# A change to a kernel

A Trainium2 kernel in Tile for eight cores. Each change is traced through the code before it is run; then its result is given, and at the end why.

## The inputs

From the reference program:

~~~python
D_MODEL = 1024
BATCH = 1
SEQ = 2048
DEPTH = 1
CHUNK = 64
D_MIX = D_MODEL
HEAD_DIM = 64
SB_HEADS = D_MIX // 2 // HEAD_DIM
SB_WIDTH = SB_HEADS * HEAD_DIM
SC_GROUPS = D_MIX // 4 // HEAD_DIM
SC_WIDTH = SC_GROUPS * HEAD_DIM
SG_HEADS = D_MIX // 4 // HEAD_DIM
SG_WIDTH = SG_HEADS * HEAD_DIM
SB_BLOCK = 128
SC_KERNEL = 3
SG_CHUNK = 128
D_FF = 4 * D_MODEL
PROJ_WIDTH = 3 * SB_WIDTH + 3 * SC_WIDTH + 2 * SG_WIDTH
N_MOD = 6
EPS = 1e-6
kernel_name = "hybrid_sb_conv_gmlp_adaln_trunk"
_drawn_inputs = setup_float32
def setup_float32(seed: int = 0) -> dict:
    key = jax.random.key(0)
    ks = jax.random.split(key, 16)
    f32 = jnp.float32
    L = DEPTH
    x = jax.random.normal(ks[0], (BATCH, SEQ, D_MODEL), f32)
    c = jax.random.normal(ks[1], (BATCH, D_MODEL), f32)
    ada_w = jax.random.normal(ks[2], (L, D_MODEL, N_MOD * D_MODEL), f32) * D_MODEL ** -0.5
    ada_b = jax.random.normal(ks[3], (L, N_MOD * D_MODEL), f32) * 0.02
    norm_mix_g = 1.0 + 0.02 * jax.random.normal(ks[4], (L, D_MODEL), f32)
    norm_mlp_g = 1.0 + 0.02 * jax.random.normal(ks[5], (L, D_MODEL), f32)
    w_in = jax.random.normal(ks[6], (L, D_MODEL, PROJ_WIDTH), f32) * D_MODEL ** -0.5
    conv_w = jax.random.normal(ks[7], (L, SC_KERNEL, SC_WIDTH), f32) * SC_KERNEL ** -0.5
    conv_b = jax.random.normal(ks[8], (L, SC_WIDTH), f32) * 0.02
    gmlp_norm_g = 1.0 + 0.02 * jax.random.normal(ks[9], (L, SG_WIDTH), f32)
    spatial_w = jax.random.normal(ks[10], (L, SG_HEADS, SG_CHUNK, SG_CHUNK), f32) * SG_CHUNK ** -0.5
    spatial_b = 1.0 + 0.1 * jax.random.normal(ks[11], (L, SG_HEADS, SG_CHUNK), f32)
    w_out = jax.random.normal(ks[12], (L, D_MIX, D_MODEL), f32) * D_MIX ** -0.5
    mlp_w1 = jax.random.normal(ks[13], (L, D_MODEL, D_FF), f32) * D_MODEL ** -0.5
    mlp_w2 = jax.random.normal(ks[14], (L, D_FF, D_MODEL), f32) * D_FF ** -0.5
    final_norm_g = 1.0 + 0.02 * jax.random.normal(ks[15], (D_MODEL,), f32)
    return {"x": x, "c": c, "ada_w": ada_w, "ada_b": ada_b,
            "norm_mix_g": norm_mix_g, "norm_mlp_g": norm_mlp_g, "w_in": w_in,
            "conv_w": conv_w, "conv_b": conv_b, "gmlp_norm_g": gmlp_norm_g,
            "spatial_w": spatial_w, "spatial_b": spatial_b, "w_out": w_out,
            "mlp_w1": mlp_w1, "mlp_w2": mlp_w2, "final_norm_g": final_norm_g}
def setup_float32(seed=0):
    import zlib
    import numpy as np
    out = dict(_drawn_inputs(seed))
    spreads = {}
    factors = {'norm_mix_g': 3.079,
     'norm_mlp_g': 13.314,
     'conv_b': 38.488,
     'gmlp_norm_g': 60.015,
     'spatial_b': 10.259,
     'final_norm_g': 7.772}
    for name, (base, spread) in spreads.items():
        noise = np.random.default_rng([zlib.crc32(name.encode()), seed]).standard_normal(out[name].shape)
        drawn = base * np.exp(spread * noise) if base else spread * noise
        out[name] = __import__('jax').numpy.asarray(drawn.astype(out[name].dtype))
    for name, factor in factors.items():
        out[name] = (out[name] * factor).astype(out[name].dtype)
    return out
def setup_inputs():
    return {k: jnp.asarray(v).astype(jnp.bfloat16) for k, v in setup_float32(0).items()}
~~~

## The kernel

This version passes the check below. Parts that the changes do not touch are left out, as marked.

~~~python
import ml_dtypes
import numpy as np
import concourse.bass as bass
import concourse.tile as tile
from concourse import mybir
ACT = mybir.ActivationFunctionType
ALU = mybir.AluOpType
BF = mybir.dt.bfloat16
F32 = mybir.dt.float32
ds = bass.ds
EPS = 1e-6
def input_shard_spec():
    return {}
def _nosync(tc, later, earlier):
    tc.add_manual_dep(
        later.ins,
        earlier.ins.name,
        mybir.DependencyInfo(mybir.DependencyClass.NoSync, mybir.DependencyReason.DATA),
        reason="order",
    )
def kernel(tc, ins, outs):
    nc = tc.nc
    out = outs[0]
    pid = nc.sync.partition_id()
    groups = [list(range(8))]
    bf = ml_dtypes.bfloat16
    cst = np.zeros((128, 3, 128), dtype=bf)
# ... lines 28 to 32 left out
    flag = np.ones((8, 1), dtype=np.float32)
    flag[0, 0] = 0.0
    flag_d = nc.inline_tensor(flag, name="flagf")
    sel = np.zeros((8, 4 * 128), dtype=bf)
    for i, r in enumerate((0, 1, 6, 7)):
        sel[r, i * 128:(i + 1) * 128] = 1.0
    sel_d = nc.inline_tensor(sel, name="selbf")
    id8_d = nc.inline_tensor(np.eye(8, dtype=np.float32), name="id8f")
    x_in = ins["x"]
    ada_w = ins["ada_w"]
    with (
        tc.sbuf_pool(name="keep", bufs=1) as keep,
        tc.sbuf_pool(name="work", bufs=2) as work,
# ... lines 46 to 52 stand in the diff
            return keep.tile(shape, dtype, name=name)
        _wk_n = [0]
        def wk(shape, dtype, tag, bufs=2):
            _wk_n[0] += 1
            return work.tile(shape, dtype, name=f"{tag}{_wk_n[0]}", tag=tag, bufs=bufs)
        ph_state = {"marker": None, "ops": []}
        def phase(set_name):
            mk = nc.scalar.preload_act_table_set(set_name)
            for o in ph_state["ops"]:
                _nosync(tc, mk, o)
            if ph_state["marker"] is not None:
                _nosync(tc, mk, ph_state["marker"])
            ph_state["marker"], ph_state["ops"] = mk, []
        def act(*a, **kw):
            i_ = nc.scalar.activation(*a, **kw)
            _nosync(tc, i_, ph_state["marker"])
            ph_state["ops"].append(i_)
            return i_
        LNEXP, SIG, GELU = "natural_log_exp_and_others", "sigmoid_and_others", "gelu_apprx_tanh_and_others"
        phase(LNEXP)
        mod1 = k1([8, 256], F32, "mod1")
        mod2 = k1([8, 512], F32, "mod2")
        rk = keep.tile([128, 8192], BF, name="rk", tag="R")
        recv = rk[:, 0:6144].rearrange("p (r w f) -> p r w f", r=8, w=3)
        mixr = [k1([128, 8, 128], BF, f"mixr{h}") for h in range(2)]
        def slot(tag, shape, dtype, name):
            return keep.tile(shape, dtype, name=name, tag=tag)
        cT = k1([128, 8], BF, "cT")
        nc.sync.dma_start(cT[:], ins["c"][0, :].rearrange("(k p) -> p k", p=128))
        early = slot("E", [128, 8, 1024], BF, "early")
        wa1 = early[:, 0:2, :].rearrange("p a b -> p (a b)").rearrange("p (k n) -> p k n", k=8)
        send = early[0:64, 2:8, :].rearrange("p a b -> p (a b)").rearrange("p (s w f) -> p s w f", s=8, w=3)
        nc.sync.dma_start(
            wa1, ada_w[0, :, ds(pid * 256, 256)].rearrange("(k p) n -> p k n", p=128)
        )
        xt = [k1([128, 1024], BF, f"x{h}") for h in range(2)]
        for h in range(2):
            nc.sync.dma_start(xt[h][:], x_in[0, ds(pid * 128 + 1024 * h, 128), :])
# ... lines 91 to 111 stand in the diff
        def win(k, c0, n):
            if c0 < 1024:
                return w_qk[:, k, c0:c0 + n]
            if c0 < 1536:
                return w_rb[:, k, c0 - 1024:c0 - 1024 + n]
            if c0 < 1792:
                return w_b[:, k, c0 - 1536:c0 - 1536 + n]
            if c0 < 2304:
# ... lines 120 to 126 stand in the diff
        gated.append(nc.sync.dma_start(w_rb[:, :, 512:1024], w_in_src[:, :, 2304:2816]))
        gated.append(nc.sync.dma_start(w_rb[:, :, 1024:1536], w_in_src[:, :, 1792:2304]))
        gated.append(nc.sync.dma_start(w_b[:, :, 0:256], w_in_src[:, :, 1536:1792]))
        flg = k1([128, 1], F32, "flg")
        gated.append(nc.sync.dma_start(flg[:], flag_d[ds(pid, 1), :].partition_broadcast(128)))
        ngB = k1([128, 256], BF, "ngB")
        gated.append(nc.sync.dma_start(ngB[:], ins["gmlp_norm_g"][0:1, :].partition_broadcast(128)))
        spw = k1([128, 4, 128], BF, "spw")
        gated.append(nc.sync.dma_start(spw[:], ins["spatial_w"][0, :, :, :].rearrange("h t s -> t h s")))
        gated2 = []
        selt = k1([8, 512], BF, "selt")
        gated.append(nc.sync.dma_start(selt[:], sel_d[:, :]))
        w2e = slot("W2", [128, 8192], BF, "w2e")
        wa2 = w2e[:, 0:4096].rearrange("p (k n) -> p k n", k=8)
        vTs = w2e[:, 4096:6144].rearrange("p (a b c) -> p a b c", a=2, b=2)
        gated2.append(nc.sync.dma_start(
            wa2, ada_w[0, :, ds(pid * 512 + 2048, 512)].rearrange("(k p) n -> p k n", p=128)
        ))
        ab2 = w2e[0:1, 6144:6656]
        gated2.append(nc.sync.dma_start(ab2, ins["ada_b"][:, ds(pid * 512 + 2048, 512)]))
        w_out = slot("WO", [128, 8, 1024], BF, "w_out")
        w_out_src = ins["w_out"][0, :, :].rearrange("(k p) n -> p k n", p=128)
        w1_src = ins["mlp_w1"][0, :, :].rearrange("(k p) n -> p k n", p=128)
        w2_src = ins["mlp_w2"][0, :, :].rearrange("(k p) n -> p k n", p=128)
        def load(dst, src, pieces=4):
            st = 8 // pieces
            return [nc.sync.dma_start(dst[:, st * j:st * j + st, :], src[:, st * j:st * j + st, :]) for j in range(pieces)]
        w1 = [None] * 4
        w2 = [None] * 4
        gated2 += load(w_out, w_out_src)
        for i in range(2):
            w1[i] = slot(f"W{i}", [128, 8, 1024], BF, f"w1_{i}")
            gated2 += load(w1[i], w1_src[:, :, 1024 * i:1024 * (i + 1)])
        epsb = k1([128, 1], F32, "epsb")
        nc.vector.memset(epsb[:], EPS)
        lnb = k1([128, 1], F32, "lnb")
        nc.vector.memset(lnb[:], 2.0 ** -46)
        nc.gpsimd.memset(recv[64:128], 0.0)
        def sync_dep(later, earlier):
            tc.add_manual_dep(
                later.ins, earlier.ins.name,
                mybir.DependencyInfo(mybir.DependencyClass.Sync, mybir.DependencyReason.DATA), reason="gate",
            )
        with tc.collective(
            replica_groups=groups,
            shared_outs=[mod1[:], mod2[:], rk[:, 0:6144], mixr[0][:], mixr[1][:]],
            sems=5,
        ) as cc:
            sems = cc.sems
            ec = wk([128, 8], F32, "ec", 1)
            act(ec[:], cT[:], ACT.Exp, scale=-1.0)
            nc.vector.tensor_scalar(ec[:], ec[:], 1.0, None, ALU.add)
            rc = wk([128, 8], F32, "rc", 1)
            nc.vector.reciprocal(rc[:], ec[:])
            ca = k1([128, 8], BF, "ca")
            nc.vector.tensor_tensor(ca[:], cT[:], rc[:], ALU.mult)
            pm = ps([1, 256], tag="z", bufs=2)
            for k in range(8):
                nc.tensor.matmul(pm[:], ca[:, k:k + 1], wa1[:, k, :], start=k == 0, stop=k == 7)
            ms1 = wk([1, 256], F32, "m")
            nc.vector.tensor_tensor(ms1[:], pm[:], ab1[:], ALU.add)
            inc = cc.remote_dma_broadcast_einops(mod1[:], ms1[:], remote_sem=sems[0], repeat="R p f -> S (R p) f")
            cc.wait_inc(sems[0], inc, acquire=[mod1[:]])
            pv = ps([128, 32], BF, tag="z", bufs=2)
            nc.tensor.transpose(pv[:], vec[:], ident[0:32, 0:32])
            vT = k1([128, 32], F32, "vT")
            nc.vector.tensor_copy(vT[:], pv[:])
            def rstd_of(src, n, p, scale, junk, after=None):
                ss_ = wk([128, 1], F32, "ss")
                i_ = nc.scalar.activation(junk, src, ACT.Square, accum_out=ss_[0:p])
                if after is not None:
                    _nosync(tc, i_, after)
                lg = wk([128, 1], F32, "lg")
                act(lg[0:p], ss_[0:p], ACT.Ln, bias=epsb[0:p], scale=scale)
                r = wk([128, 1], F32, "rstd", 4)
# ... lines 202 to 221 stand in the diff
                                 start=True, stop=True, is_transpose=True)
            mT = k1([128, 8, 2], F32, "mT")
            gate1 = nc.vector.tensor_copy(mT[:], pt[:].rearrange("p j r -> p r j"))
            for g_ in gated:
                sync_dep(g_, gate1)
            mTf = mT[:].rearrange("p r j -> p (r j)")
            shT = mTf[:, 0:8]
            aT = k1([128, 8], F32, "aT")
            nc.vector.scalar_tensor_tensor(aT[:], mTf[:, 8:16], 1.0, vT[:, 0:8], ALU.add, ALU.mult)
            hT = slot("T4", [128, 8, 260], BF, "hT")
# ... lines 232 to 244 stand in the diff
                    pq = ps2([128, 2, 256])
                    for j in range(2):
                        c0 = which * 512 + (2 * mm + j) * 128
                        for k in range(8):
                            nc.tensor.matmul(
                                pq[:, j, :], win(k, c0, 128),
                                hT[:, k, 0:256],
                                start=k == 0, stop=k == 7,
                            )
                    for half in range(2):
                        dst = send[:, 4 * mm + half:4 * mm + half + 3:2, which, :]
                        src = pq[64 * half:64 * half + 64, :, :]
                        if half:
                            nc.vector.tensor_copy(dst, src)
                        else:
                            nc.scalar.copy(dst, src)
            inc = cc.remote_dma_broadcast_einops(
                recv[0:64].rearrange("p r w f -> p r (w f)"),
                send.rearrange("p s w f -> p s (w f)"),
# ... lines 264 to 269 stand in the diff
            kS = rk[:, 6144:8192].rearrange("p (a b c) -> p a b c", a=2, b=2)
            nc.gpsimd.memset(kS[64:128], 0.0)
            nc.gpsimd.memset(vTs[64:128], 0.0)
            gate2 = None
            ks_ops = []
            for half in range(2):
                for w_, dstt in ((1, kS), (2, vTs)):
                    for par in range(2):
                        src = recv[0:64, :, w_, 128 * half + par:128 * half + 128:2]
                        d_ = dstt[0:64, par, half, :].rearrange("p (r i) -> p r i", r=8)
                        i_ = (nc.vector.tensor_copy if w_ == 1 else nc.gpsimd.tensor_copy)(d_, src)
                        if w_ == 1:
                            ks_ops.append(i_)
                        if gate2 is None:
                            gate2 = i_
            for g_ in gated2:
                sync_dep(g_, gate2)
            def keys(t_, b, par):
                return t_[:, par, b // 4, 128 * (b % 4):128 * (b % 4) + 128]
            spT = k1([128, 4, 128], BF, "spT")
# ... lines 290 to 305 stand in the diff
                        nc.tensor.matmul(t_[:], win(k, c0, 128), hT[:, k, :], start=k == 0, stop=k == 7)
                csb = wk([128, 260], F32, "m")
                nc.scalar.copy(csb[:], pc[:])
                u = wk([128, 2, 130], F32, "m")
                u_op = nc.vector.tensor_tensor(u[:, :, 2:130], phh[:, 0:256].rearrange("p (a b) -> p a b", a=2),
                                        csb[:, 0:256].rearrange("p (a b) -> p a b", a=2), ALU.mult)
                for o_ in ks_ops:
                    _nosync(tc, u_op, o_)
                nc.vector.tensor_tensor(u[:, :, 0:2], phh[:, 256:260].rearrange("p (a b) -> p a b", a=2),
                                        csb[:, 256:260].rearrange("p (a b) -> p a b", a=2), ALU.mult)
                y = wk([128, 2, 128], F32, "yc", 1)
                nc.vector.tensor_scalar(y[:], u[:, :, 2:130], vT[:, 20 + cc_:21 + cc_], vT[:, 22 + cc_:23 + cc_], ALU.mult, ALU.add)
                nc.vector.scalar_tensor_tensor(y[:], u[:, :, 1:129], vT[:, 18 + cc_:19 + cc_], y[:], ALU.mult, ALU.add)
                nc.vector.scalar_tensor_tensor(y[:], u[:, :, 0:128], vT[:, 16 + cc_:17 + cc_], y[:], ALU.mult, ALU.add)
                nc.vector.tensor_tensor(
# ... lines 321 to 436 stand in the diff
            sgT = k1([128, 2, 256], BF, "sgT")
            for h in range(2):
# ... lines 439 to 445 stand in the diff
                sg = wk([128, 256], BF, "sg", 1)
                for hd in range(4):
# ... lines 448 to 466 stand in the diff
            m2T = k1([128, 8, 4], F32, "m2T")
            nc.vector.tensor_copy(m2T[:], pt2[:].rearrange("p j r -> p r j"))
            m2f = m2T[:].rearrange("p r j -> p (r j)")
            sh2 = m2f[:, 8:16]
            a2 = k1([128, 8], F32, "a2")
            nc.vector.scalar_tensor_tensor(a2[:], m2f[:, 16:24], 1.0, vT[:, 8:16], ALU.add, ALU.mult)
            w1[2] = slot("W2", [128, 8, 1024], BF, "w1_2")
            w2[0] = slot("S0", [128, 8, 1024], BF, "w2_0")
            for g_ in load(w1[2], w1_src[:, :, 2048:3072]) + load(w2[0], w2_src[:, 0:8, :]):
                sync_dep(g_, gate3)
            x1 = [late[:, 0:1024], late[:, 1024:2048]]
            hidA = slot("H", [128, 32, 128], BF, "hidA")
            hids = [hidA[:], late[:, 2048:4096].bitcast(BF).rearrange("p (a b) -> p a b", a=32)]
            h2t = slot("T4", [128, 2, 8, 130], BF, "h2t")
# ... lines 481 to 487 stand in the diff
                            lhs = mixr[half][:, 2 * k, :]
                        elif k < 6:
# ... lines 490 to 496 stand in the diff
            def mix_b(half):
                xr = x1[half]
                xm = wk([128, 1024], BF, "xn")
# ... lines 500 to 506 stand in the diff
                    if k % 2:
                        nc.vector.tensor_scalar(h2[:, k, :], p_[:, k], a2[:, k:k + 1], sh2[:, k:k + 1], ALU.mult, ALU.add)
                    else:
                        nc.scalar.activation(h2[:, k, :], p_[:, k], ACT.Identity, bias=sh2[:, k:k + 1], scale=a2[:, k:k + 1])
                return h2
            def mlp1(half, h2, f0, f1, alloc):
                hid = hids[half]
                for f4 in range(f0, f1):
                    ph = alloc([128, 4, 128])
                    for j in range(4):
                        f = 4 * f4 + j
                        for k in range(8):
                            nc.tensor.matmul(ph[:, j, :], w1[f // 8][:, k, 128 * (f % 8):128 * (f % 8) + 128], h2[:, k, :],
                                             start=k == 0, stop=k == 7)
                    rl = wk([128, 4, 128], BF, "rl")
                    nc.scalar.activation(rl[:], ph[:], ACT.Relu)
                    nc.vector.tensor_tensor(hid[:, 4 * f4:4 * f4 + 4, :], rl[:], rl[:], ALU.mult)
            pms = {}
            def mlp2(half, n, f0, f1):
                if f0 == 0:
                    pms[half, n] = ps([128, 512], tag="cP", bufs=2)
                for f in range(f0, f1):
                    nc.tensor.matmul(pms[half, n][:], hids[half][:, f, :], w2[f // 8][:, f % 8, 512 * n:512 * n + 512],
                                     start=f == 0, stop=f == 31)
            def mlp_end(half, n):
                xr = x1[half]
                sl = slice(512 * n, 512 * n + 512)
                tmp = wk([128, 512], F32, "m")
                nc.vector.tensor_tensor(tmp[:], pms[half, n][:], gB[1][:, sl], ALU.mult)
                nc.vector.tensor_tensor(xr[:, sl], xr[:, sl], tmp[:], ALU.add)
# ... lines 537 to 547 stand in the diff
                mlp2(0, n, 0, 8)
            mix_a(1)
            h2b = mix_b(1)
            fgB = slot("GM", [128, 1024], BF, "fgB")
            nc.sync.dma_start(fgB[:], ins["final_norm_g"][:].unsqueeze(0).partition_broadcast(128))
            RB2 = slot("RB", [128, 8, 1536], BF, "rb2")
            w1[3] = RB2[:, :, 0:1024]
            load(w1[3], w1_src[:, :, 3072:4096])
            w2[1] = slot("WO", [128, 8, 1024], BF, "w2_1")
            w2[2] = slot("R", [128, 8, 1024], BF, "w2_2")
            load(w2[2], w2_src[:, 16:24, :])
            load(w2[1], w2_src[:, 8:16, :])
# ... lines 560 to 566 stand in the diff
            w2[3] = slot("W0", [128, 8, 1024], BF, "w2_3")
            load(w2[3], w2_src[:, 24:32, :])
        fos = [wk([128, 1024], BF, "xn") for h in range(2)]
        fins = [slot("W1", [128, 8, 1024], BF, "finA"), slot("W2", [128, 8, 1024], BF, "finB")]
        with tc.collective(replica_groups=groups, shared_outs=[fins[0][:], fins[1][:]], sems=2) as cc:
            for half in range(2):
                if half == 0:
# ... lines 574 to 577 left out
                else:
                    sss = []
                    for n in range(2):
                        mlp2(1, n, 0, 32)
                        sss.append(mlp_end(1, n))
                st = wk([128, 1], F32, "ss")
                nc.vector.tensor_tensor(st[:], sss[0][:], sss[1][:], ALU.add)
                lg = wk([128, 1], F32, "lg")
# ... lines 586 to 590 left out
                inc = cc.remote_dma_broadcast_einops(fins[half][:], fo[:], remote_sem=cc.sems[half], repeat="R p f -> S p R f")
                cc.wait_inc(cc.sems[half], inc, acquire=[fins[half][:]])
# ... lines 593 to 595 left out
~~~

## The check

Each version is built for the chip and then run in the instruction-level simulator with its race detector on. The run must end, and the outputs must be finite and agree with the reference within bounds. A version can fail by a data race, a semaphore race, a deadlock, NaN or inf, wrong values, a read of memory that it has not written, or a refusal by the build. The simulator fills memory that was never written with NaN and refuses most reads of bytes that still belong to an earlier tile. Tile gives a tile its slot at its first write; tiles of one tag take their slots in the order in which the code first writes them, while other ready work may be reordered; a deadlock over slots is found when the kernel is built.

## Change 1, to the kernel above

~~~diff
--- before.py
+++ after.py
@@ -46,7 +46,7 @@
         tc.psum_pool(name="psum", bufs=1) as psum,
     ):
         _ps_n = [0]
-        def ps(shape, dtype=F32, tag="ps", bufs=5):
+        def ps(shape, dtype=F32, tag="ps", bufs=2):
             _ps_n[0] += 1
             return psum.tile(shape, dtype, name=f"{tag}{_ps_n[0]}", tag=tag, bufs=bufs)
         def k1(shape, dtype, name):
@@ -91,21 +91,6 @@
         c_bf = k1([128, 3, 128], BF, "c_bf")
         nc.sync.dma_start(c_bf[:].rearrange("p a b -> p (a b)"), cst_d[:, :])
         ident, tri, comp = c_bf[:, 0, :], c_bf[:, 1, :], c_bf[:, 2, :]
-        ab1 = wk([1, 256], BF, "t_")
-        nc.sync.dma_start(ab1[:], ins["ada_b"][:, ds(pid * 256, 256)])
-        xh = wk([4, 1024], BF, "w")
-        x_pair = x_in[0, :, :].rearrange("(a two) d -> a two d", two=2)
-        nc.sync.dma_start(xh[0:2, :], x_pair[ds((pid * 64 + 1023) & 1023, 1), :, :].rearrange("o two d -> (o two) d"))
-        nc.sync.dma_start(xh[2:4, :], x_in[0, ds(pid * 128 + 1022, 2), :])
-        vec = k1([32, 128], BF, "vec")
-        nc.gpsimd.memset(vec[:], 0.0)
-        nc.sync.dma_start(vec[0:8, :], ins["norm_mix_g"][0, :].rearrange("(k p) -> k p", p=128))
-        nc.sync.dma_start(vec[8:16, :], ins["norm_mlp_g"][0, :].rearrange("(k p) -> k p", p=128))
-        nc.sync.dma_start(vec[16:22, :], ins["conv_w"][0, :, :].rearrange("a (k p) -> (a k) p", p=128))
-        nc.sync.dma_start(vec[22:24, :], ins["conv_b"][0, :].rearrange("(k p) -> k p", p=128))
-        nc.sync.dma_start(vec[24:28, :], ins["spatial_b"][0, :, :])
-        id8 = k1([8, 8], F32, "id8")
-        nc.sync.dma_start(id8[:], id8_d[:, :])
         w_qk = slot("S0", [128, 8, 1024], BF, "w_qk")
         w_rb = slot("RB", [128, 8, 1536], BF, "w_rb")
         w_b = slot("H", [128, 8, 512], BF, "w_b")
@@ -120,7 +105,23 @@
                 return w_rb[:, k, c0 - 1792 + 1024:c0 - 1792 + 1024 + n]
             return w_rb[:, k, c0 - 2304 + 512:c0 - 2304 + 512 + n]
         w_in_src = ins["w_in"][0, :, :].rearrange("(k p) n -> p k n", p=128)
-        nc.sync.dma_start(w_qk[:, :, 0:512], w_in_src[:, :, 0:512])
+        ab1 = wk([1, 256], BF, "t_")
+        nc.sync.dma_start(ab1[:], ins["ada_b"][:, ds(pid * 256, 256)])
+        for j in range(2):
+            nc.sync.dma_start(w_qk[:, 4 * j:4 * j + 4, 0:512], w_in_src[:, 4 * j:4 * j + 4, 0:512])
+        xh = wk([4, 1024], BF, "w")
+        x_pair = x_in[0, :, :].rearrange("(a two) d -> a two d", two=2)
+        nc.sync.dma_start(xh[0:2, :], x_pair[ds((pid * 64 + 1023) & 1023, 1), :, :].rearrange("o two d -> (o two) d"))
+        nc.sync.dma_start(xh[2:4, :], x_in[0, ds(pid * 128 + 1022, 2), :])
+        vec = k1([32, 128], BF, "vec")
+        nc.gpsimd.memset(vec[:], 0.0)
+        nc.sync.dma_start(vec[0:8, :], ins["norm_mix_g"][0, :].rearrange("(k p) -> k p", p=128))
+        nc.sync.dma_start(vec[8:16, :], ins["norm_mlp_g"][0, :].rearrange("(k p) -> k p", p=128))
+        nc.sync.dma_start(vec[16:22, :], ins["conv_w"][0, :, :].rearrange("a (k p) -> (a k) p", p=128))
+        nc.sync.dma_start(vec[22:24, :], ins["conv_b"][0, :].rearrange("(k p) -> k p", p=128))
+        nc.sync.dma_start(vec[24:28, :], ins["spatial_b"][0, :, :])
+        id8 = k1([8, 8], F32, "id8")
+        nc.sync.dma_start(id8[:], id8_d[:, :])
         gated = []
         gated.append(nc.sync.dma_start(w_qk[:, :, 512:1024], w_in_src[:, :, 512:1024]))
         gated.append(nc.sync.dma_start(w_rb[:, :, 0:512], w_in_src[:, :, 1024:1536]))
@@ -202,20 +203,28 @@
                 act(r[0:p], lg[0:p], ACT.Exp, scale=-0.5)
                 return r
             xn = [wk([128, 1024], BF, "xn") for h in range(2)]
+            ss2 = wk([128, 2], F32, "ss2", 1)
+            nc.scalar.activation(xn[0][:], xt[0][:], ACT.Square, accum_out=ss2[:, 0:1])
+            nc.vector.tensor_tensor_reduce(
+                out=xn[1][:], in0=xt[1][:], in1=xt[1][:], op0=ALU.mult, op1=ALU.add,
+                scale=1.0, scalar=0.0, accum_out=ss2[:, 1:2],
+            )
+            lg2 = wk([128, 2], F32, "lg2", 1)
+            act(lg2[:], ss2[:], ACT.Ln, bias=epsb[:], scale=1.0 / 1024)
+            r2 = wk([128, 2], F32, "r2", 1)
+            act(r2[:], lg2[:], ACT.Exp, scale=-0.5)
             for h in range(2):
-                r = rstd_of(xt[h][:], 1024, 128, 1.0 / 1024, xn[h][:])
-                nc.vector.tensor_scalar(xn[h][:], xt[h][:], r[:], None, ALU.mult)
+                nc.vector.tensor_scalar(xn[h][:], xt[h][:], r2[:, h:h + 1], None, ALU.mult)
+            pts = []
+            for k in range(8):
+                if k % 3 == 0:
+                    pts.append(ps([128, 3, 256], BF, tag=("ps", "ps", "oP")[k // 3]))
+                pk = pts[-1][:, k % 3]
+                nc.tensor.transpose(pk[:, 0:128], xn[0][:, 128 * k:128 * (k + 1)], ident)
+                nc.tensor.transpose(pk[:, 128:256], xn[1][:, 128 * k:128 * (k + 1)], ident)
             xnh = wk([4, 1024], BF, "w")
             r = rstd_of(xh[:], 1024, 4, 1.0 / 1024, xnh[:])
             nc.vector.tensor_scalar(xnh[:], xh[:], r[0:4], None, ALU.mult)
-            pts = []
-            for k in range(8):
-                if k % 3 == 0:
-                    pts.append(ps([128, 3, 260], BF, bufs=3))
-                pk = pts[-1][:, k % 3]
-                nc.tensor.transpose(pk[:, 0:128], xn[0][:, 128 * k:128 * (k + 1)], ident)
-                nc.tensor.transpose(pk[:, 128:256], xn[1][:, 128 * k:128 * (k + 1)], ident)
-                nc.tensor.transpose(pk[:, 256:260], xnh[0:4, 128 * k:128 * (k + 1)], ident[0:4, 0:4])
             pt = ps([128, 2, 8], F32, tag="cP", bufs=2)
             for j in range(2):
                 nc.tensor.matmul(pt[:, j, :], mod1[:, 128 * j:128 * (j + 1)], id8[:],
@@ -232,13 +241,13 @@
             for k in range(8):
                 pk = pts[k // 3][:, k % 3]
                 if k % 2:
-                    nc.vector.tensor_scalar(hT[:, k, :], pk, aT[:, k:k + 1], shT[:, k:k + 1], ALU.mult, ALU.add)
+                    nc.vector.tensor_scalar(hT[:, k, 0:256], pk, aT[:, k:k + 1], shT[:, k:k + 1], ALU.mult, ALU.add)
                 else:
-                    nc.scalar.activation(hT[:, k, :], pk, ACT.Identity, bias=shT[:, k:k + 1], scale=aT[:, k:k + 1])
+                    nc.scalar.activation(hT[:, k, 0:256], pk, ACT.Identity, bias=shT[:, k:k + 1], scale=aT[:, k:k + 1])
             _alt = [0]
             def ps2(shape, dtype=F32):
                 _alt[0] += 1
-                t_ = (("ps", 3), ("z", 2), ("ps", 3), ("cP", 2), ("z", 2), ("ps", 3), ("cP", 2))[_alt[0] % 7]
+                t_ = (("ps", 2), ("z", 2), ("cP", 2), ("oP", 2))[_alt[0] % 4]
                 return ps(shape, dtype, tag=t_[0], bufs=t_[1])
             for which in range(3):
                 for mm in range(2):
@@ -264,6 +273,11 @@
                 remote_sem=sems[1], rearrange="R p S f -> S p R f",
             )
             cc.wait_inc(sems[1], inc, acquire=[rk[:, 0:6144]])
+            ph4 = ps([128, 8, 4], BF)
+            for k in range(8):
+                nc.tensor.transpose(ph4[:, k], xnh[0:4, 128 * k:128 * (k + 1)], ident[0:4, 0:4])
+            for k in range(8):
+                nc.vector.tensor_scalar(hT[:, k, 256:260], ph4[:, k], aT[:, k:k + 1], shT[:, k:k + 1], ALU.mult, ALU.add)
             nc.vector.tensor_scalar(hT[:, :, 256:258], hT[:, :, 256:258], flg[:], None, ALU.mult)
             vS = k1([128, 8, 2, 64], BF, "vS")
             qT = recv[:, :, 0, :]
@@ -290,16 +304,114 @@
             guv = []
             phase(GELU)
             for h in range(2):
-                pg = ps([128, 512], bufs=3)
+                pg = ps([128, 512], bufs=2)
                 for k in range(8):
                     nc.tensor.matmul(pg[:], hT[:, k, 128 * h:128 * h + 128], win(k, 2304, 512),
                                      start=k == 0, stop=k == 7)
                 g = k1([128, 512], BF, f"guv{h}")
                 act(g[:], pg[:], ACT.Gelu_apprx_tanh)
                 guv.append(g)
+            pvS = [ps([128, 4, 2, 64], tag="cP", bufs=2), ps([128, 4, 2, 64], tag="cP", bufs=2)]
+            for b in range(8):
+                p_ = pvS[b // 4][:, b % 4]
+                for par in range(2):
+                    nc.tensor.matmul(p_[:, par, :], keys(vTs, b, par), ident[:, 0:64], start=b % 4 == 0 and par == 0,
+                                     stop=True, skip_group_check=True)
+            for j in range(2):
+                nc.scalar.copy(vS[:, 4 * j:4 * j + 4, 0, :], pvS[j][:, :, 0, :])
+                nc.vector.tensor_copy(vS[:, 4 * j:4 * j + 4, 1, :], pvS[j][:, :, 1, :])
+            late = slot("E", [128, 4096], F32, "late")
+            osend_t = [slot("OS", [64, 8, 128], BF, "osend0"), None]
+            ring_t = slot("RB", [128, 6, 2, 512], F32, "ring")
+            ring = [ring_t[:, i] for i in range(6)] + [
+                late[:, 2048 + 1024 * i:3072 + 1024 * i].rearrange("p (a b) -> p a b", a=2) for i in range(2)
+            ]
+            ring_n = [0]
+            att = {}
+            acc = {}
+            def attention(half, order):
+                if half and osend_t[1] is None:
+                    osend_t[1] = slot("OS", [64, 8, 128], BF, "osend1")
+                osend = osend_t[half]
+                tiles = {}
+                phase(SIG)
+                for c, b in order:
+                    t0 = 256 if b == 2 * c + 1 else 0
+                    bt = ring[ring_n[0] % 8]
+                    ring_n[0] += 1
+                    for par in range(2):
+                        z = ps([128, 512], tag="z", bufs=2)
+                        r0 = 4 * (c % 2) + t0 // 128
+                        att["last_z"] = nc.tensor.matmul(
+                            z[:, t0:512], keys(kS, b, par),
+                            qT[:, r0:4 * (c % 2) + 4, 128 * half:128 * half + 128],
+                            start=True, stop=True,
+                        )
+                        att["last_sig"] = act(bt[:, par, t0:512], z[:, t0:512], ACT.Sigmoid, scale=-0.125 if par else 0.125)
+                        if b >= 2 * c:
+                            att["last_sel"] = nc.gpsimd.affine_select(
+                                bt[:, par, t0:t0 + 256], bt[:, par, t0:t0 + 256], pattern=[[1, 256]],
+                                compare_op=ALU.is_gt, fill=float(par), base=-par, channel_multiplier=-2,
+                            )
+                    tiles[c, b] = (bt, t0)
+                phase(LNEXP)
+                lgs = {}
+                def stay(c, b):
+                    bt, t0 = tiles[c, b]
+                    m = wk([128, 512], F32, "m")
+                    nc.vector.scalar_tensor_tensor(m[:, t0:], bt[:, 0, t0:], 1.0, bt[:, 1, t0:], ALU.subtract, ALU.mult)
+                    lg = wk([128, 512], BF, "lgm", 3)
+                    att["last_ln"] = act(lg[:, t0:], m[:, t0:], ACT.Ln, bias=lnb[:], scale=-1.0)
+                    lgs[c, b] = lg
+                for o_ in order[:2]:
+                    stay(*o_)
+                for n_, (c, b) in enumerate(order):
+                    bt, t0 = tiles[c, b]
+                    if n_ + 2 < len(order):
+                        stay(*order[n_ + 2])
+                    lg = lgs[c, b]
+                    top = b == 2 * c + 1
+                    if top:
+                        acc[c] = (ps([128, 512], tag="cP", bufs=2), ps([128, 4, 64], tag="oP", bufs=2))
+                    cP, oP = acc[c]
+                    b16 = wk([128, 2, 512], BF, "b16", 3)
+                    nc.gpsimd.tensor_copy(b16[:, 0, t0:], bt[:, 0, t0:])
+                    nc.gpsimd.tensor_scalar(b16[:, 1, t0:], bt[:, 1, t0:], -1.0, 1.0, ALU.mult, ALU.add)
+                    nc.tensor.matmul(cP[:, t0:], tri, lg[:, t0:], start=top, stop=True, skip_group_check=True)
+                    X = wk([128, 512], BF, "X", 3)
+                    att["last_exp"] = act(X[:, t0:], cP[:, t0:], ACT.Exp)
+                    if b:
+                        nc.tensor.matmul(cP[:, t0:], comp, lg[:, t0:], start=False, stop=True, skip_group_check=True)
+                    w = wk([128, 2, 512], BF, "w")
+                    t_ = wk([128, 512], BF, "t_")
+                    nc.vector.tensor_tensor(t_[:, t0:], bt[:, 1, t0:], X[:, t0:], ALU.mult)
+                    nc.vector.tensor_tensor(w[:, 1, t0:], b16[:, 1, t0:], X[:, t0:], ALU.mult)
+                    nc.vector.tensor_tensor(w[:, 0, t0:], b16[:, 0, t0:], t_[:, t0:], ALU.mult)
+                    for tb in range(t0 // 128, 4):
+                        for par in range(2):
+                            nc.tensor.matmul(
+                                oP[:, tb, :], w[:, par, 128 * tb:128 * tb + 128], vS[:, b, par, :],
+                                start=top and tb == 2 and par == 0, stop=True, skip_group_check=True,
+                            )
+                    if b == 0:
+                        osb = wk([128, 4, 64], BF, "osb")
+                        nc.vector.tensor_copy(osb[:], oP[:])
+                        p_ = ps([128, 2, 128], BF, tag="oP", bufs=2)
+                        for j in range(2):
+                            nc.tensor.transpose(p_[:, j], osb[:, 2 * j:2 * j + 2, :].rearrange("p a b -> p (a b)"), ident)
+                        s0 = 4 * (c % 2)
+                        nc.scalar.copy(osend[:, s0:s0 + 4:2, :], p_[0:64])
+                        nc.vector.tensor_copy(osend[:, s0 + 1:s0 + 4:2, :], p_[64:128])
+            def send_half(half):
+                inc = cc.remote_dma_broadcast_einops(
+                    mixr[half][0:64], osend_t[half][:], remote_sem=sems[3 + half], rearrange="R p S f -> S p R f",
+                )
+                cc.wait_inc(sems[3 + half], inc, acquire=[mixr[half][:]])
+                return nc.vector.tensor_copy(mixr[half][64:128, 0:8:2, :], mixr[half][0:64, 1:8:2, :])
+            attention(0, ((1, 3), (1, 2), (1, 1), (0, 1), (1, 0), (0, 0)))
             convT = k1([128, 2, 256], BF, "convT")
             for cc_ in range(2):
-                pb, pc, phh = ps([128, 260], bufs=3), ps([128, 260], bufs=3), ps([128, 260], bufs=3)
+                pb, pc, phh = ps([128, 260], bufs=2), ps([128, 260], bufs=2), ps([128, 260], bufs=2)
                 for t_, base in ((pc, 1792), (phh, 2048), (pb, 1536)):
                     c0 = base + 128 * cc_
                     for k in range(8):
@@ -321,116 +433,16 @@
                     convT[:, cc_, :].rearrange("p (a b) -> p a b", a=2),
                     pb[:, 0:256].rearrange("p (a b) -> p a b", a=2), y[:], ALU.mult,
                 )
-            p_ = ps([128, 4, 128], BF, bufs=3)
+            p_ = ps([128, 4, 128], BF, bufs=2)
             for h in range(4):
                 nc.tensor.transpose(p_[:, h], spw[:, h, :], ident)
             nc.vector.tensor_copy(spT[:], p_[:])
             nc.vector.memset(spT[64:128, :, 0:64], 0.0)
-            pvS = [ps([128, 4, 2, 64], tag="cP", bufs=2), ps([128, 4, 2, 64], tag="cP", bufs=2)]
-            for b in range(8):
-                p_ = pvS[b // 4][:, b % 4]
-                for par in range(2):
-                    nc.tensor.matmul(p_[:, par, :], keys(vTs, b, par), ident[:, 0:64], start=b % 4 == 0 and par == 0,
-                                     stop=True, skip_group_check=True)
-            for j in range(2):
-                nc.scalar.copy(vS[:, 4 * j:4 * j + 4, 0, :], pvS[j][:, :, 0, :])
-                nc.vector.tensor_copy(vS[:, 4 * j:4 * j + 4, 1, :], pvS[j][:, :, 1, :])
-            late = slot("E", [128, 4096], F32, "late")
-            osend_t = [slot("OS", [64, 8, 128], BF, "osend0"), None]
-            ring_t = slot("RB", [128, 6, 2, 512], F32, "ring")
-            ring = [ring_t[:, i] for i in range(6)] + [
-                late[:, 2048 + 1024 * i:3072 + 1024 * i].rearrange("p (a b) -> p a b", a=2) for i in range(2)
-            ]
-            ring_n = [0]
-            att = {}
-            def attention(half, chunks):
-                phase(SIG)
-                if half and osend_t[1] is None:
-                    osend_t[1] = slot("OS", [64, 8, 128], BF, "osend1")
-                osend = osend_t[half]
-                tiles = {}
-                order = [(c, b) for c in chunks for b in range(2 * c + 1, -1, -1)]
-                for c, b in order:
-                    t0 = 256 if b == 2 * c + 1 else 0
-                    bt = ring[ring_n[0] % 8]
-                    ring_n[0] += 1
-                    for par in range(2):
-                        z = ps([128, 512], tag="z", bufs=2)
-                        r0 = 4 * (c % 2) + t0 // 128
-                        nc.tensor.matmul(
-                            z[:, t0:512], keys(kS, b, par),
-                            qT[:, r0:4 * (c % 2) + 4, 128 * half:128 * half + 128],
-                            start=True, stop=True,
-                        )
-                        act(bt[:, par, t0:512], z[:, t0:512], ACT.Sigmoid, scale=-0.125 if par else 0.125)
-                        if b >= 2 * c:
-                            att["last_sel"] = nc.gpsimd.affine_select(
-                                bt[:, par, t0:t0 + 256], bt[:, par, t0:t0 + 256], pattern=[[1, 256]],
-                                compare_op=ALU.is_gt, fill=float(par), base=-par, channel_multiplier=-2,
-                            )
-                    tiles[c, b] = (bt, t0)
-                phase(LNEXP)
-                lgs = {}
-                def stay(c, b):
-                    bt, t0 = tiles[c, b]
-                    m = wk([128, 512], F32, "m")
-                    nc.vector.scalar_tensor_tensor(m[:, t0:], bt[:, 0, t0:], 1.0, bt[:, 1, t0:], ALU.subtract, ALU.mult)
-                    lg = wk([128, 512], BF, "lgm", 4)
-                    att["last_ln"] = act(lg[:, t0:], m[:, t0:], ACT.Ln, bias=lnb[:], scale=-1.0)
-                    lgs[c, b] = lg
-                for o_ in order[:2]:
-                    stay(*o_)
-                for n_, (c, b) in enumerate(order):
-                    bt, t0 = tiles[c, b]
-                    if n_ + 2 < len(order):
-                        stay(*order[n_ + 2])
-                    lg = lgs[c, b]
-                    top = b == 2 * c + 1
-                    if top:
-                        cP = ps([128, 512], tag="cP", bufs=2)
-                        oP = ps([128, 4, 64], tag="oP", bufs=1)
-                        tiles[c] = (cP, oP)
-                    cP, oP = tiles[c]
-                    b16 = wk([128, 3, 512], BF, "b16")
-                    nc.gpsimd.tensor_copy(b16[:, 0:2, t0:], bt[:, :, t0:])
-                    nc.gpsimd.tensor_scalar(b16[:, 2, t0:], bt[:, 1, t0:], -1.0, 1.0, ALU.mult, ALU.add)
-                    nc.tensor.matmul(cP[:, t0:], tri, lg[:, t0:], start=top, stop=True, skip_group_check=True)
-                    X = wk([128, 512], BF, "X")
-                    att["last_exp"] = act(X[:, t0:], cP[:, t0:], ACT.Exp)
-                    if b:
-                        nc.tensor.matmul(cP[:, t0:], comp, lg[:, t0:], start=False, stop=True, skip_group_check=True)
-                    w = wk([128, 2, 512], BF, "w")
-                    nc.vector.tensor_tensor(w[:, 1, t0:], b16[:, 2, t0:], X[:, t0:], ALU.mult)
-                    t_ = wk([128, 512], BF, "t_")
-                    nc.vector.tensor_tensor(t_[:, t0:], b16[:, 1, t0:], X[:, t0:], ALU.mult)
-                    nc.vector.tensor_tensor(w[:, 0, t0:], b16[:, 0, t0:], t_[:, t0:], ALU.mult)
-                    for tb in range(t0 // 128, 4):
-                        for par in range(2):
-                            nc.tensor.matmul(
-                                oP[:, tb, :], w[:, par, 128 * tb:128 * tb + 128], vS[:, b, par, :],
-                                start=top and tb == 2 and par == 0, stop=True, skip_group_check=True,
-                            )
-                    if b == 0:
-                        osb = wk([128, 4, 64], BF, "osb")
-                        nc.vector.tensor_copy(osb[:], oP[:])
-                        p_ = ps([128, 2, 128], BF, tag="z", bufs=2)
-                        for j in range(2):
-                            nc.tensor.transpose(p_[:, j], osb[:, 2 * j:2 * j + 2, :].rearrange("p a b -> p (a b)"), ident)
-                        s0 = 4 * (c % 2)
-                        nc.scalar.copy(osend[:, s0:s0 + 4:2, :], p_[0:64])
-                        nc.vector.tensor_copy(osend[:, s0 + 1:s0 + 4:2, :], p_[64:128])
-            def send_half(half):
-                inc = cc.remote_dma_broadcast_einops(
-                    mixr[half][0:64], osend_t[half][:], remote_sem=sems[3 + half], rearrange="R p S f -> S p R f",
-                )
-                cc.wait_inc(sems[3 + half], inc, acquire=[mixr[half][:]])
-                return nc.vector.tensor_copy(mixr[half][64:128, 0:8:2, :], mixr[half][0:64, 1:8:2, :])
-            pm2 = ps([1, 512], bufs=3)
+            pm2 = ps([1, 512], bufs=2)
             for k in range(8):
                 nc.tensor.matmul(pm2[:], ca[:, k:k + 1], wa2[:, k, :], start=k == 0, stop=k == 7)
             ms2 = wk([1, 512], F32, "m")
             nc.vector.tensor_tensor(ms2[:], pm2[:], ab2, ALU.add)
-            attention(0, (1, 0))
             with tc.issue_after(att["last_sel"].ins):
                 inc = cc.remote_dma_broadcast_einops(mod2[:], ms2[:], remote_sem=sems[2], repeat="R p f -> S (R p) f")
             cc.wait_inc(sems[2], inc, acquire=[mod2[:]])
@@ -439,7 +451,7 @@
                 vn = wk([128, 256], BF, "vn", 1)
                 r = rstd_of(guv[h][:, 256:512], 256, 128, 1.0 / 256, vn[:], after=att["last_exp"])
                 nc.vector.scalar_tensor_tensor(vn[:], guv[h][:, 256:512], r[:], ngB[:], ALU.mult, ALU.mult)
-                pmx = ps([128, 256], bufs=3)
+                pmx = ps([128, 256], bufs=2)
                 for hd in range(4):
                     nc.tensor.matmul(pmx[:, 64 * hd:64 * hd + 64], spT[:, hd, :], vn[:, 64 * hd:64 * hd + 64],
                                      start=hd == 0, stop=True, skip_group_check=True)
@@ -448,19 +460,19 @@
                     sl = slice(64 * hd, 64 * hd + 64)
                     nc.vector.scalar_tensor_tensor(sg[:, sl], pmx[:, sl], vT[:, 24 + hd:25 + hd], guv[h][:, sl],
                                                    ALU.add, ALU.mult)
-                p_ = ps([128, 2, 128], BF, bufs=3)
+                p_ = ps([128, 2, 128], BF, bufs=2)
                 for j in range(2):
                     nc.tensor.transpose(p_[:, j], sg[:, 128 * j:128 * j + 128], ident)
                 nc.scalar.copy(sgT[:, :, 128 * h:128 * h + 128], p_[:])
             gate3 = send_half(0)
             gB = [slot("GM", [128, 1024], BF, "gmB"), k1([128, 1024], BF, "gfB")]
-            mod2b = wk([8, 512], BF, "X")
+            mod2b = wk([8, 512], BF, "X", 3)
             nc.scalar.copy(mod2b[:], mod2[:])
             for i in range(4):
-                p_ = ps([128, 512], bufs=3)
+                p_ = ps([128, 512], bufs=2)
                 nc.tensor.matmul(p_[:], selt[:, 128 * i:128 * i + 128], mod2b[:], start=True, stop=True)
                 nc.scalar.copy(gB[i // 2][:, 512 * (i % 2):512 * (i % 2) + 512], p_[:])
-            pt2 = ps([128, 4, 8], F32, bufs=3)
+            pt2 = ps([128, 4, 8], F32, bufs=2)
             for j in range(4):
                 nc.tensor.matmul(pt2[:, j, :], mod2[:, 128 * j:128 * (j + 1)], id8[:],
                                  start=True, stop=True, is_transpose=True)
@@ -481,7 +493,7 @@
             def mix_a(half):
                 xr = x1[half]
                 for n in range(2):
-                    po = ps([128, 512], bufs=3)
+                    po = ps([128, 512], bufs=2)
                     order = [4, 5, 6, 7, 0, 1, 2, 3]
                     for i, k in enumerate(order):
                         if k < 4:
@@ -490,7 +502,9 @@
                             lhs = convT[:, k - 4, 128 * half:128 * half + 128]
                         else:
                             lhs = sgT[:, k - 6, 128 * half:128 * half + 128]
-                        nc.tensor.matmul(po[:], lhs, w_out[:, k, 512 * n:512 * n + 512], start=i == 0, stop=i == 7)
+                        i_ = nc.tensor.matmul(po[:], lhs, w_out[:, k, 512 * n:512 * n + 512], start=i == 0, stop=i == 7)
+                        if half == 0 and n == 0 and i == 4:
+                            _nosync(tc, i_, att["z1"])
                     sl = slice(512 * n, 512 * n + 512)
                     nc.vector.tensor_tensor(xr[:, sl], po[:], gB[0][:, sl], ALU.mult)
                     nc.gpsimd.tensor_tensor(xr[:, sl], xr[:, sl], xt[half][:, sl], ALU.add)
@@ -500,7 +514,7 @@
                 r = rstd_of(xr, 1024, 128, 1.0 / 1024, xm[:])
                 nc.vector.tensor_scalar(xm[:], xr, r[:], None, ALU.mult)
                 h2 = h2t[:, half, :, 0:128]
-                p_ = ps([128, 8, 128], BF, bufs=3)
+                p_ = ps([128, 8, 128], BF, bufs=2)
                 for k in range(8):
                     nc.tensor.transpose(p_[:, k], xm[:, 128 * k:128 * k + 128], ident)
                 for k in range(8):
@@ -537,11 +551,13 @@
                 ss_ = wk([128, 1], F32, "ssn", 4)
                 nc.scalar.activation(fos[half][:, sl], xr[:, sl], ACT.Square, accum_out=ss_[:])
                 return ss_
-            attention(1, (2,))
-            ps3 = lambda shape, dtype=F32: ps(shape, dtype, bufs=3)
+            attention(1, ((3, 7), (3, 6), (3, 5), (2, 5), (3, 4), (2, 4)))
+            att["z1"], att["sig1"] = att["last_z"], att["last_sig"]
+            attention(1, ((3, 3), (2, 3), (3, 2), (2, 2)))
+            ps3 = lambda shape, dtype=F32: ps(shape, dtype, bufs=2)
             mix_a(0)
             h2a = mix_b(0)
-            attention(1, (3,))
+            attention(1, ((3, 1), (2, 1), (3, 0), (2, 0)))
             send_half(1)
             mlp1(0, h2a, 0, 6, ps3)
             for n in range(2):
@@ -560,7 +576,7 @@
             _b = [0]
             def ps5(shape, dtype=F32):
                 _b[0] += 1
-                t_ = (("ps", 3), ("z", 2))[_b[0] % 2]
+                t_ = (("ps", 2), ("z", 2))[_b[0] % 2]
                 return ps(shape, dtype, tag=t_[0], bufs=t_[1])
             mlp1(0, h2a, 6, 8, ps5)
             mlp1(1, h2b, 0, 8, ps5)
~~~

### Trace

1. Hunks in order.
 - `ps` default `bufs` 5 -> 2 (PSUM tag `ps`).
 - Loads of `ab1`, `xh`, `vec`, `id8` move below the `w_qk/w_rb/w_b` slots. The first `w_qk` load splits in two.
 - Norm: `ss2`, `lg2`, `r2` are added, with `tensor_tensor_reduce` for half 1. `pts` becomes [128,3,256] on tags ps, ps, oP, and the halo columns leave it.
 - `hT` evacuation covers 0:256; `ps2` rotates over ps, z, cP, oP.
 - `ph4` (tag ps) fills `hT[:, k, 256:260]` after the recv wait.
 - `pvS`, `late`, `ring_t` (tag RB) and the attention code move above the conv block. `attention(0, ...)` now runs before conv. `acc` persists across calls, oP has 2 buffers, and `b16`, `lgm`, `X` have 3.
 - Conv, `spT` and `pm2` follow attention(0); their `ps` bufs go 3 -> 2.
 - `_nosync` on `att["z1"]` is added in `mix_a`; attention(1) is split into 6, 4 and 4 blocks.

2. PSUM count. Tags are ps 2, z 2, cP 2, oP 2, which is 8 banks. Before they were ps 3, z 2, cP 2, oP 1, also 8. The Trainium skill's PSUM page gives 8 banks of 2 KiB per partition. `pts` uses 3*256*2 = 1536 bytes and `pq` uses 2*256*4 = 2048 bytes, each within one bank. This closes.

3. Norm. Both columns of `ss2` are written, `[:, 0:1]` by ACT and `[:, 1:2]` by DVE, before `act(lg2[:], ss2[:], ...)` reads both. The accumulator is F32. Inputs and output of the reduce are SBUF tiles starting at partition 0. The printed lines do not show the builder's signature for `tensor_tensor_reduce`, so nothing is concluded from it.

4. Does any read of `hT` columns 256:260 come before they are written? The q/k/v matmuls read `hT[:, k, 0:256]`, and GELU reads `128*h:128*h+128`. Only conv reads `hT[:, k, :]`. The writer `nc.vector.tensor_scalar(hT[:, k, 256:260], ph4[:, k], ...)` and the `flg` multiply both stand before conv. `xnh` holds its `w` slot until the `ph4` transposes, which come before attention's first `w`. This closes.

5. Accumulator pairs. In attention(0) the order is (1,3),(1,2),(1,1),(0,1),(1,0),(0,0). Chunk 1 takes one cP and one oP, then chunk 0 takes the second of each. At (1,0), `osb` copies chunk 1's oP. The transpose tile `p_` of tag oP then takes the slot thus freed. At (0,0), `osb` copies chunk 0's oP and the next `p_` follows. No cycle arises here. In attention(1), chunks 3 and 2 take two pairs across the calls, and `mix_a/mix_b` use only tag ps between them. This closes.

6. Ring positions. The calls take 6, 6, 4 and 4 entries modulo 8. No call holds more than 8, and each later call reuses positions whose earlier readers stand earlier in the code. This closes.

7. What memory backs the ring? `w_rb = slot("RB", [128, 8, 1536], BF, ...)` is 8*1536*2 = 24576 bytes. `ring_t = slot("RB", [128, 6, 2, 512], F32, "ring")` is 6*2*512*4 = 24576 bytes. `slot` calls `keep.tile(..., tag=tag)` with `keep` at `bufs=1`. Both tiles therefore share one slot, and the first write of `ring_t` needs every access to `w_rb` finished.

8. Which accesses to `w_rb` remain? Conv runs `for t_, base in ((pc, 1792), (phh, 2048), (pb, 1536))` with `win(k, c0, 128)`. The load `w_rb[:, :, 1024:1536]` from columns 1792:2304 and the printed return `w_rb[:, k, c0 - 1792 + 1024:...]` show that `pc` and `phh` read `w_rb`, for `cc_` = 0 and 1. In the old order conv preceded the ring's first write. Now attention(0) precedes conv, so the release of `w_rb` depends on 32 matmuls (2 trips * 2 tiles * 8) that the code writes later.

9. Is that alone a deadlock? Not necessarily, since Tile may run ready work ahead. Suppose attention stops at its first write, `act(bt[:, par, t0:512], z[:, t0:512], ACT.Sigmoid, ...)`, with `bt = ring[0]`. The two z slots fill and wait. Can conv run to its end in the meantime?

10. Conv, trip `cc_ = 0`. The tag ps has two slots. After the two `pg` tiles are read by GELU, `pc` and `phh` can take them; their operands `hT` and `w_rb` are ready. `pb` is the third ps tile, so it needs `pc` released. `pc` has one reader: `nc.scalar.copy(csb[:], pc[:])`, with `csb = wk([128, 260], F32, "m")`.

11. Can `csb` get its `m` slot? Tiles of one tag are first written in code order. Attention(0) now stands before conv, and its `stay` makes `m = wk([128, 512], F32, "m")` for each of six blocks. Its first write is `nc.vector.scalar_tensor_tensor(m[:, t0:], bt[:, 0, t0:], 1.0, bt[:, 1, t0:], ...)`. All six precede `csb` in tag `m`. Each needs its sigmoid output, and blocks 0 to 5 all lie in `ring_t`, because `ring = [ring_t[:, i] for i in range(6)] + [...]`. None can be written until `ring_t` has its slot.

12. The cycle: sigmoid into `ring[0]` waits for `w_rb`'s release. That release waits for the conv matmuls of `pc` and `phh` at `cc_ = 1`. Those come in tag ps after `pb` of `cc_ = 0`, which waits for `pc` of `cc_ = 0`. That waits for `csb`, which waits in tag `m` for attention's `m` tiles, which wait for the sigmoids. The cycle closes.

13. Could another route break it? Three ps buffers would let `pb` of trip 0 be written, but `pc` of trip 1 would still need a slot freed by `csb` or by `u`, and `u` is also tag `m`. So the `m` order blocks trip 1 with either count. Positions `ring[6]` and `ring[7]` lie in `late`, but attention(0) takes entries 0 to 5. No printed line rebinds `w_rb` or moves the conv weights elsewhere.

14. Remaining places. `att["z1"]` is set before `mix_a(0)` is called, and that edge joins an earlier TensorE matmul to a later one; nothing found here makes the earlier one wait for `mix_a(0)`, so it likely adds no cycle. SBUF: `b16` goes from 2*3072 to 3*2048 bytes, equal; `lgm` loses 1024 and `X` gains 1024; the new statistics tiles are a few bytes each. No growth matters. Activation sets: `phase(SIG)` then `phase(LNEXP)` bracket each call, and `rstd_of` after attention finds LNEXP. Closed.

15. Weighing. The RB slot cycle holds on every schedule that follows the tag order, and it is met when slots are assigned, before any simulation. The only possible earlier fault is a builder objection to the new reduce, which the printed lines do not support. The forecast is a deadlock over slots, found when the kernel is built: `ring_t` waits for `w_rb`, whose conv readers sit behind attention's own `m` tiles.

Verdict before the run: it deadlocks (chance of passing: 5 in 100).

### Result

The version deadlocked.

~~~text
concourse.bass_interp.DeadlockException: Deadlock detected!
Tile w2_2_1627 (needed by I-1628, InstDMACopy from kernel.py::154) is waiting for a slot of tag 'R' of pool 'keep' (bufs=1); all of that tag's slots are held by rk_108.
Tile ps36_658 (needed by I-677, InstMatmult from kernel.py::418) is waiting for a slot of tag 'ps' of pool 'psum' (bufs=2); all of that tag's slots are held by ps37_659, ps38_660.
Tile ring_450 (needed by I-454, InstActivation from kernel.py::67) is waiting for a slot of tag 'RB' of pool 'keep' (bufs=1); all of that tag's slots are held by w_rb_122.
Tile z20_462 (needed by I-463, InstMatmult from kernel.py::345) is waiting for a slot of tag 'z' of pool 'psum' (bufs=2); all of that tag's slots are held by z18_452, z19_456.
Tile w2_1_1626 (needed by I-1632, InstDMACopy from kernel.py::154) is waiting for a slot of tag 'WO' of pool 'keep' (bufs=1); all of that tag's slots are held by w_out_156.
Tile w2_3_1996 (needed by I-1997, InstDMACopy from kernel.py::154) is waiting for a slot of tag 'W0' of pool 'keep' (bufs=1); all of that tag's slots are held by w1_0_161.
If the tiles on a line above must be live at the same time, raise bufs= for their tag or give some of them another tag.
Core 0, ins I-455, InstTensorScalarAffineSelect from kernel.py::352 deadlocked waiting for instruction I-454, InstActivation from kernel.py::67 to complete in instruction I-455
Core 0, ins I-459, InstTensorScalarAffineSelect from kernel.py::352 deadlocked waiting for instruction I-458, InstActivation from kernel.py::67 to complete in instruction I-459
Core 0, ins I-464, InstActivation from kernel.py::67 deadlocked waiting for instruction I-463, InstMatmult from kernel.py::345 to complete in instruction I-464
Core 0, ins I-467, InstMatmult from kernel.py::345 deadlocked waiting for instruction I-463, InstMatmult from kernel.py::345 to start in instruction I-467
[cut]
~~~

## Trying a fix

Steps 7 to 12 found this fault. `ring_450` (I-454) needs `w_rb_122` released. `ps36_658` (I-677, conv's `pb`) waits behind `ps37_659` and `ps38_660`, which are `pc` and `phh` of step 10. The other slot lines wait downstream. The message is cut.

~~~diff
--- before.py
+++ after.py
@@ -103,5 +103,5 @@
                 return w_b[:, k, c0 - 1536:c0 - 1536 + n]
             if c0 < 2304:
-                return w_rb[:, k, c0 - 1792 + 1024:c0 - 1792 + 1024 + n]
+                return w_qk[:, k, c0 - 1792:c0 - 1792 + n]
             return w_rb[:, k, c0 - 2304 + 512:c0 - 2304 + 512 + n]
         w_in_src = ins["w_in"][0, :, :].rearrange("(k p) n -> p k n", p=128)
@@ -127,5 +127,4 @@
         gated.append(nc.sync.dma_start(w_rb[:, :, 0:512], w_in_src[:, :, 1024:1536]))
         gated.append(nc.sync.dma_start(w_rb[:, :, 512:1024], w_in_src[:, :, 2304:2816]))
-        gated.append(nc.sync.dma_start(w_rb[:, :, 1024:1536], w_in_src[:, :, 1792:2304]))
         gated.append(nc.sync.dma_start(w_b[:, :, 0:256], w_in_src[:, :, 1536:1792]))
         flg = k1([128, 1], F32, "flg")
@@ -274,4 +273,5 @@
             )
             cc.wait_inc(sems[1], inc, acquire=[rk[:, 0:6144]])
+            nc.sync.dma_start(w_qk[:, :, 0:512], w_in_src[:, :, 1792:2304])
             ph4 = ps([128, 8, 4], BF)
             for k in range(8):
~~~

Conv's weights go to `w_qk[:, :, 0:512]` once the q matmuls have read it, so `w_rb` ends with the v and GELU matmuls, all written before attention, and `ring_t` gets its slot. No byte of SBUF is added. `w2_0` of tag S0 now waits for conv too, but its load is written after conv and nothing in conv needs it. The risk left is a fault this deadlock hid, such as the new reduce's values or an ordering in the split attention. Chance of passing: 79 in 100.

The patched version passed the check.

The run confirms that the slot cycle is gone and that no second fault stood behind it in the check; it was not run on a chip. The patch cures the fault and keeps the new order. It gives up the early load of columns 1792:2304 and lets `w2_0` wait for conv. The forecast's "Conv's weights go to" `w_qk` is too wide: `pb` still reads `w_b`. Giving `csb` and `u` another tag is an untried place.

## Why change 1 failed

The deciding rule is that a one-slot tag passes on only after every access to its old tile, joined with the rule that tiles of one tag are first written in code order. The second is stated under the check. The first is how Tile releases a tile, and the message agrees with it: `w_rb_122` still holds tag RB while `ring_450` waits. Before the change, conv was written ahead of the ring's first write, so its reads of `w_rb` and its `m` tiles came before attention's.

On a chip. The build stops while the instructions are being ordered, so no program exists and nothing reaches a chip.

The trace in hindsight. Steps 7 to 12 decided it, and they hold. The printed message has no line for tag `m`, so step 11's link rests on the Tile rule. Step 13's claim about three ps buffers is not run. Step 3 left the builder's view of `tensor_tensor_reduce` open; the patched version keeps that line and passes, so the builder accepts it. The trace named no second fault, and the patched version showed none.

To carry over. When a block is moved ahead of another, list for each tag in which it first writes a tile the accesses to the tile whose slot it takes that now come later. Then check whether those accesses can finish, given the slots and the first-write order of every tag that they depend on, directly or through other instructions.
